# A change to a kernel

A Trainium2 kernel in raw Bass. Each change is traced through the code before it is run; then its result is given, and at the end why.

## The inputs

From the reference program:

~~~python
D_MODEL = 1024
BATCH = 1
SEQ = 256
DEPTH = 2
DEC_BATCH = 8
DEC_SEQ = 8
PAST_LEN = 256
PAGE_SIZE = 128
MIX_W = D_MODEL // 2
HG_DK = 128
HG_HEADS = MIX_W // HG_DK
HG_DV = MIX_W // HG_HEADS
HG_CHUNK = 64
NSA_HD = 64
NSA_HEADS = MIX_W // NSA_HD
NSA_KV_HEADS = 2
NSA_GROUP = NSA_HEADS // NSA_KV_HEADS
KV_W = NSA_KV_HEADS * NSA_HD
CMP_BLOCK = 32
CMP_STRIDE = 16
SLC_BLOCK = 64
TOP_N = 16
WINDOW = 512
WIN_QBLOCK = 128
SLC_QBLOCK = 64
ROPE_THETA = 500000.0
ROPE_DIM = NSA_HD // 4
D_FF = ((8 * D_MODEL // 3) + 127) // 128 * 128
CONV_W = 3
N_BRANCH = 2
NORM_EPS = 1e-6
NEG_INF = -1e30
LB_FLOOR = 1e-30
FORCE_SCORE = 1e9
IN_SIZES = (MIX_W, MIX_W, MIX_W, MIX_W, MIX_W, KV_W, KV_W, KV_W, KV_W, KV_W, KV_W, 3 * NSA_HEADS, N_BRANCH * D_MODEL)
kernel_name = 'hgrn2_nsa_convffn_hybrid_step'
~~~

The reference program's inputs, by name, type and shape:

~~~text
x_prompt: float32 [1, 256, 1024]
x_sample: float32 [8, 8, 1024]
cache_cmp_kv: float32 [2, 20, 128, 2, 2, 64]
cache_slc_kv: float32 [2, 20, 128, 2, 2, 64]
cache_win_kv: float32 [2, 8, 256, 2, 2, 64]
state_hgrn: float32 [2, 8, 4, 128, 128]
state_conv: float32 [2, 8, 2, 2816]
page_table: int32 [8, 2]
norm_mix: float32 [2, 1024]
w_in: float32 [2, 1024, 5400]
hg_lower: float32 [2, 512]
hg_norm: float32 [2, 128]
cmp_pe: float32 [2, 2, 32, 64]
cmp_w1: float32 [2, 2, 32, 64, 64]
cmp_w2: float32 [2, 2, 64, 64]
w_branch: float32 [2, 2, 512, 1024]
w_out: float32 [2, 1024, 1024]
norm_ffn: float32 [2, 1024]
w_gate_up: float32 [2, 1024, 5632]
conv_w: float32 [2, 3, 2816]
conv_b: float32 [2, 2816]
w_down: float32 [2, 2816, 1024]
norm_final: float32 [1024]
~~~

## The kernel

This version passes the check below. Parts that the changes do not touch are left out, as marked.

~~~python
from contextlib import ExitStack
import concourse.bass as bass
from concourse import mybir
F32 = mybir.dt.float32
F32R = mybir.dt.float32r
I32 = mybir.dt.int32
ALU = mybir.AluOpType
ACT = mybir.ActivationFunctionType
AX = mybir.AxisListType
P = 128
D, DEPTH, SEQ, NSEQ, STEPS, PAST = 1024, 2, 256, 8, 8, 256
PAGE, NPAGE, POOLN = 128, 2, 20
MIX, HH, HD = 512, 4, 128
NH, KVH, GRP, ND = 8, 2, 4, 64
KD = D // P
SMP = NSEQ * STEPS
T = SEQ + SMP
DFF = 2816
NJ = DFF // P
JPB = 2
NCB = 15
NCS = NSEQ + 1
CHUNK = 64
NEG = -1e30
EPS = 1e-6
SCALE = ND ** -0.5
C_HQ, C_HF, C_HI, C_HG, C_NQ, C_KC, C_KS, C_GT, C_MG = 0, 512, 1024, 1536, 2048, 2560, 2816, 3328, 3352
TM = [P, P, SMP]
LEVELS = [0, 1, 2, 4, 8, 16, 32]
# ... lines 30 to 40 left out
DMAS.update(par=7, cmp=2 * NSEQ, w_kvc=2, w_cmp=4, kv0=4 * NPAGE + 4, kv1=4 * NPAGE + 4, st0=2, st1=2, br0=3,
            br1=3)
# ... lines 43 to 64 left out
UNIT_COLS = 2048
# ... lines 66 to 77 left out
def ax_plan():
# ... lines 79 to 85 left out
    for n in range(4):
        out += level_plan(2 * n)
        out += [(f"sc{n}_{r}", "V") for r in range(GRP)] + [(f"scc{n}", "V")]
        out += turned(n - 1) if n else []
        out += level_plan(2 * n + 1) if 2 * n + 1 < len(LEVELS) else []
        out += [("gsel0", "V"), ("gsel1", "V")] if n == 0 else []
    out += [(f"krt{h}", "AV"[h % 2]) for h in range(HH)]
    for hb in range(2):
        out += [(f"skt{hb}_{x}", "AV"[x % 2]) for x in range(4)]
        out += turned(3) if hb == 0 else []
        out += [(f"ds{c}", "V") for c in (2 * hb, 2 * hb + 1)]
# ... lines 97 to 105 stand in the diff
    out += [(f"cv{n}", "V") for n in range(6)]
    return out + [(f"dn1_{m}", "V") for m in range(4)]
def level_plan(k):
    return [(f"lv{k}", "V")] + ([(f"lvs{k}", "V")] if LEVELS[k] < STEPS else [])
MM_PLAN, AX_PLAN = mm_plan(), ax_plan()
class Banks:
    def __init__(self, plan, banks, full, emptied):
        self.no = {name: n for n, (name, _) in enumerate(plan)}
        self.plan, self.banks, self.full, self.emptied = plan, banks, full, emptied
    def bank(self, name):
        return self.banks[self.no[name] % len(self.banks)]
    def filled(self, name):
        return self.full, self.no[name] + 1
    def emptied_at(self, name):
        n = self.no[name]
        who = self.plan[n][1]
        return self.emptied[who], sum(1 for _, e in self.plan[:n + 1] if e == who)
# ... lines 123 to 125 left out
class Steps:
    def __init__(self, eng):
        self.eng, self.count, self.last = eng, {}, None
    def up(self, sem):
        self.count[sem.name] = self.count.get(sem.name, 0) + 1
        self.last = (sem, self.count[sem.name])
        return sem, 1
    def settled(self):
        return self.last
CONST = {}
# ... lines 136 to 142 stand in the diff
NFIRST = CONST["perm"][1]
def hybrid_step(nc, x_prompt, x_sample, cache_cmp, cache_slc, cache_win, state_hgrn, state_conv, page_table, norm_mix,
                w_in, hg_lower, hg_norm, cmp_pe, cmp_w1, cmp_w2, w_branch, w_out, norm_ffn, w_gate_up, conv_w, conv_b,
                w_down, norm_final, consts, y_p, y_s, cmp_p, cmp_s, slc_p, slc_s, win_p, win_s, hg_p, hg_s, cv_p,
                cv_s):
    ctx = ExitStack()
    with ctx:
        def sb(name, cols, dt=F32):
            return ctx.enter_context(nc.sbuf_tensor(name, [P, cols], dt))
# ... lines 152 to 157 left out
        hT = sb("hT", KD * T)[:, :].rearrange("p (k t) -> p k t", k=KD)
        cst_all = sb("consts", NCONST)
        mixb_at = (nc.sbuf_base + 31) // 32 * 32
        mixb = sb("mixb", 14592)
# ... lines 162 to 165 left out
        oN = work[:, 0:4 * T].rearrange("p (m t) -> p m t", m=4)
# ... lines 167 to 177 left out
        prm = sb("prm", 160)
# ... lines 179 to 187 left out
        smb = [sb(f"sm{n}", 16) for n in range(2)]
# ... lines 189 to 192 left out
        epsb = sb("epsb", 1)
        pages = sb("pages", 16, I32)
        def con(name, rows=P):
            a, b = CONST[name]
            return cst_all[0:rows, a:b]
        ident, ones = con("ident"), con("ones")
        def part(buf, at, cols):
            return buf[:, at:at + cols]
# ... lines 201 to 216 stand in the diff
        oN_low = part(work_r, 0, 4 * T).rearrange("p (m t) -> p m t", m=4)
        m_low = nc.alloc_sbuf_tensor_at("merged_low", [P, KD * T], F32R, offset=attb_at)[:, :].rearrange(
            "p (k t) -> p k t", k=KD)
        act_r = nc.alloc_sbuf_tensor_at("act_parts", [P, 2 * NJ * T], F32R, offset=mixb_at)
        h_low = nc.alloc_sbuf_tensor_at("h_low", [P, KD * T], F32R, offset=hT_at)[:, :].rearrange(
            "p (k t) -> p k t", k=KD)
        h_high = part(work_r, 1280 + 2 * UNIT_COLS, KD * T).rearrange("p (k t) -> p k t", k=KD)
        oH_low, oH_high, oN_high = (part(act_r, at, 4 * T).rearrange("p (m t) -> p m t", m=4)
                                    for at in (0, 5120, 6400))
        m_high = part(act_r, 2560, KD * T).rearrange("p (k t) -> p k t", k=KD)
# ... lines 227 to 246 left out
        S1 = CHUNK
        def slot(b):
            s = BNO[b] % NSLOT
            return ring[:, s * SLOT:(s + 1) * SLOT]
# ... lines 251 to 257 left out
        def unit_high(u):
            b, _, n = SPLIT[u]
            at = 1280 + UNIT_COLS * (u % 2)
# ... lines 261 to 264 left out
        mmb = [ctx.enter_context(nc.psum_tensor(f"mm{n}", [P, 512], F32)) for n in range(4)]
# ... lines 266 to 271 left out
        def lsem(name):
            s = sem(name)
            first.setdefault("range", []).append(s)
            return s
        down_read = lsem("down_unit_read")
        kv_stored = lsem("keys_and_values_stored")
        on_hi, oh_hi, m_hi, m_lo = lsem("on_high"), lsem("oh_high"), lsem("merged_high"), lsem("merged_low_ready")
        on_ready = lsem("on_parts_ready")
        w_high, w_low, h_hi, h_lo = lsem("weights_high"), lsem("weights_low"), lsem("h_high"), lsem("h_low_ready")
        stored = lsem("outputs_stored")
        state_stored = [lsem("state_stored0"), lsem("state_stored1")]
        mm_full, mm_act, mm_dve = lsem("mm_full"), lsem("mm_emptied_by_act"), lsem("mm_emptied_by_dve")
        ax_full, ax_act, ax_dve = lsem("ax_full"), lsem("ax_emptied_by_act"), lsem("ax_emptied_by_dve")
        dve_step, act_step, pool_step = lsem("dve_step"), lsem("act_step"), lsem("pool_step")
        squares_dve, squares_act, rs_ready, h_ready = (lsem("squares_dve"), lsem("squares_act"), lsem("rs_ready"),
                                                       lsem("h_ready"))
        x_ready, squares_x = lsem("x_ready"), lsem("squares_of_new_x")
        prm_ready = lsem("params_ready")
        k_roped = lsem("k_roped")
        rows_ready = lsem("compressor_rows_ready")
        qraw_ready, q_ready, qs_ready = lsem("qraw_ready"), lsem("q_ready"), lsem("q_sample_ready")
        hid_ready, kraw_ready, kc_ready = lsem("hidden_ready"), lsem("kcmp_raw_ready"), lsem("kcmp_ready")
        sig_ready, mul_ready = lsem("sigmoid_ready"), lsem("hgrn_inputs_ready")
        ql_ready, kl_ready, r_done = lsem("q_level_ready"), lsem("k_level_ready"), lsem("r_updated")
# ... lines 296 to 302 stand in the diff
        glast_ready, cvo_ready, xin_in, y_ready = lsem("glast_ready"), lsem("cvo_ready"), lsem("x_in"), lsem("y_ready")
        reset = first["range"]
        nums = sorted(s.num for s in reset)
        assert nums == list(range(nums[0], nums[0] + len(nums)))
        MM = Banks(MM_PLAN, mmb, mm_full, {"A": mm_act, "V": mm_dve})
        AXR = Banks(AX_PLAN, axb, ax_full, {"A": ax_act, "V": ax_dve})
        down_units = [u for u, (b, _, _) in enumerate(SPLIT) if b[:2] == "dn"]
# ... lines 310 to 324 left out
        def landed_at(b, l):
            return landed[BNO[b] % NSLOT], l * SLOT_TOTAL[BNO[b] % NSLOT] + LANDED[b]
# ... lines 327 to 331 left out
        def _(sp):
# ... lines 333 to 461 left out
            def layer(lay, last):
                for n, b in enumerate(BLOCKS):
                    stores_before(b, lay)
                    if n + NSLOT < NBLK or not last:
                        if b == "cmp":
                            sp.wait_ge(rows_ready, NSEQ)
                        elif b in LAST_USE:
                            R = MM if LAST_USE[b] in MM.no else AXR
# ... lines 470 to 489 left out
        def _(pe):
            def begin(R, name):
                w = R.vacant(name)
                if w:
                    pe.wait_ge(*w)
                return R.bank(name)
            def mm(out, lhsT, rhs, start, stop):
                return nc.tensor.matmul(out, lhsT, rhs, start=start, stop=stop)
            def tr(out, in_):
                return nc.tensor.transpose(out, in_, ident[0:in_.shape[0], 0:in_.shape[0]])
            pe.wait_ge(first_consts_in, 16)
            pe.wait_ge(xin_in, 64)
            for k in range(KD + 1):
# ... lines 503 to 509 left out
                last.then_inc(ax_full, 1)
# ... lines 511 to 513 left out
            def norm(name, l_sq):
# ... lines 515 to 521 left out
                last.then_inc(ax_full, 1)
# ... lines 523 to 529 left out
            def square_sum(bank, k):
                pe.wait_ge(squares_x, k + 1)
                last = mm(bank[:, 0:T], ones, sq[:, k, :], k == 0, k == KD - 1)
                if k == KD - 1:
                    last.then_inc(ax_full, 1)
# ... lines 535 to 538 left out
            def split_tile(R, name, u, h, x_high, x_low, tile_ready=None):
                bank = begin(R, name)
                kn = SPLIT[u][2]
                for k in range(kn):
                    if tile_ready is not None:
                        pe.wait_ge(tile_ready[0], tile_ready[1] + k + 1)
                    last = split_products(bank[:, 0:T], unit_high(u)[:, k, h, :], unit_of(u, ring_r)[:, k, h, :],
                                          x_high[:, k, :], x_low[:, k, :], k == 0, k == kn - 1)
                last.then_inc(R.full, 1)
            def plain(w, c0):
                return lambda v, k: v[:, k, c0:c0 + P]
            def hgrn_values(i, l):
                if i == 0:
                    pe.wait_ge(*landed_at("w_hi", l))
                w = kt_of("w_hi", KD, 512)
                bank = begin(MM, f"hi{i}")
                for k in range(KD):
                    last = mm(bank[0:TM[i], :], hT[:, k, P * i:P * i + TM[i]], w[:, k, :], k == 0, k == KD - 1)
                last.then_inc(mm_full, 1)
            def out_gate(h, l):
                if h == 0:
# ... lines 560 to 570 stand in the diff
                    pe.wait_ge(*landed_at(mg, l))
                w = kt_of(mg, KD, 512)
                feature_tile(f"mg{'ab'[y]}{m}", w, plain(w, 256 * y + P * (m % 2)))
            def level(kk):
                m = LEVELS[kk]
                pe.wait_ge(ql_ready, kk + 1)
                pe.wait_ge(kl_ready, kk + 1)
                qs, ks = (qH, kH) if m == 0 else (qL, kL)
# ... lines 579 to 581 left out
                for h in range(HH):
                    for c in range(4):
                        at = (c // 2) * 256 + h * S1
                        last = mm(bank[64 * (c % 2):64 * (c % 2) + 64, at:at + S1], ks[:, h, S1 * c:S1 * c + S1],
                                  qs[:, h, S1 * c:S1 * c + S1], True, True)
                last.then_inc(ax_full, 1)
                if m < STEPS:
# ... lines 589 to 591 left out
                    last.then_inc(ax_full, 1)
            def scores(n):
# ... lines 594 to 596 left out
                for r in range(GRP):
# ... lines 598 to 601 left out
                    last.then_inc(ax_full, 1)
# ... lines 603 to 605 left out
                last.then_inc(ax_full, 1)
            def values(n):
# ... lines 608 to 610 left out
                for x in range(2 * (i + 1)):
# ... lines 612 to 615 left out
                    last.then_inc(ax_full, 1)
# ... lines 617 to 619 left out
                last.then_inc(ax_full, 1)
                bank = begin(AXR, f"ov{n}")
                out = bank[64 * g:64 * g + 64, :]
                pe.wait_ge(*AXR.emptied_at(f"tpc{n}"))
                pe.wait_ge(*AXR.emptied_at(f"tp{n}_{2 * i + 1}"))
# ... lines 625 to 629 left out
                last.then_inc(ax_full, 1)
            def sample_scores(n, hb, g):
# ... lines 632 to 637 left out
                last.then_inc(ax_full, 1)
# ... lines 639 to 671 left out
            def layer(l):
# ... lines 673 to 745 left out
                banks = [begin(AXR, "hidk"), begin(AXR, "hidv")]
# ... lines 747 to 753 left out
                for j in range(16):
                    for v in range(2):
                        rows = cmpT[:, v].rearrange("p g s t -> p (g s) t")[:, :, j:j + 8 * NCB - 7:8]
# ... lines 757 to 766 left out
                last.then_inc(ax_full, 1)
                bank = begin(AXR, "kcr")
                pe.wait_ge(kraw_ready, 1)
                mm(bank[:, 0:NCS * NCB], con("perm"), kraw.rearrange("p s n -> p (s n)"), True, True).then_inc(
                    ax_full, 1)
                for n in range(3):
# ... lines 773 to 777 left out
                    last.then_inc(ax_full, 1)
                for n in range(4):
                    level(2 * n)
                    if n == 0:
                        pe.wait_ge(q_ready, 4)
                        pe.wait_ge(*AXR.emptied_at("kt1"))
                        pe.wait_ge(*AXR.emptied_at("vc2"))
# ... lines 785 to 794 left out
                    if n == 0:
                        for hb in range(2):
                            bank = begin(AXR, f"gsel{hb}")
                            mm(bank[:, 0:24], con("sel", SMP)[:, P * hb:P * hb + P], gts[0:SMP, 2, :], True,
                               True).then_inc(ax_full, 1)
# ... lines 800 to 802 left out
                pe.wait_ge(kl_ready, len(LEVELS) + 1)
                for h in range(HH):
# ... lines 805 to 807 left out
                    last.then_inc(ax_full, 1)
                pe.wait_ge(qs_ready, 1)
                for hb in range(2):
                    pe.wait_ge(*landed_at(f"kv{hb}", l))
                    kv = slot(f"kv{hb}").rearrange("p (w s a c) -> p w s a c", w=2, s=4, a=2)
                    for x in range(4):
# ... lines 814 to 817 left out
                        last.then_inc(ax_full, 1)
# ... lines 819 to 821 left out
                    for c in (2 * hb, 2 * hb + 1):
                        bank = begin(AXR, f"ds{c}")
                        if c == 0:
                            pe.wait_ge(*AXR.emptied_at("krt3"))
                            pe.wait_ge(*AXR.emptied_at("krt2"))
                        rows = slice(64 * (c % 2), 64 * (c % 2) + 64)
# ... lines 828 to 830 left out
                        last.then_inc(ax_full, 1)
                    pe.wait_ge(*AXR.emptied_at(f"skt{hb}_3"))
                    pe.wait_ge(*AXR.emptied_at(f"skt{hb}_2"))
                    for g in range(KVH):
                        n = 4 + 2 * hb + g
                        sample_scores(n, hb, g)
                        merge_gate(2 * hb + g, 1, l)
                        if n < 7:
                            merge_gate(2 * hb + g + 1, 0, l)
# ... lines 840 to 874 stand in the diff
                        pe.wait_ge(w_low, u + 1)
                        if n == 0:
                            pe.wait_ge(on_ready if y else oh_ready, 1)
                        for m in range(4):
                            split_tile(AXR, f"br{'ab'[y]}{4 * n + m}", u, m, src, low)
                    if n == 0:
                        split_gates(6)
                        split_gates(7)
# ... lines 883 to 897 left out
                for u in down_units:
                    b, a, kn = SPLIT[u]
                    mh, n = int(b[2]), int(b[4:])
                    R = (MM, AXR)[mh]
                    if u == DNU + 2:
                        pe.wait_ge(glast_ready, 1)
                        for c in range(6):
# ... lines 905 to 907 left out
                            last.then_inc(ax_full, 1)
# ... lines 909 to 932 left out
            last.then_inc(ax_full, 1)
# ... lines 934 to 945 left out
        def _(sc):
            def A(out, in_, f, **kw):
                return nc.scalar.activation(out, in_, f, **kw)
# ... lines 949 to 959 left out
            def layer(l):
                st = Steps(sc)
                AB, MB = AXR.bank, MM.bank
                def take(R, name):
                    sc.wait_ge(*R.filled(name))
                    return R.bank(name)
# ... lines 966 to 997 left out
                for v, name in enumerate(("hidk", "hidv")):
                    rows = slice(64 * v, 64 * v + 64)
                    A(hbias[rows, 0:1], AB(name)[rows, 300:301], ACT.Copy).then_inc(*st.up(act_step))
                sc.wait_ge(*st.settled())
                for v, name in enumerate(("hidk", "hidv")):
                    rows = slice(64 * v, 64 * v + 64)
# ... lines 1004 to 1014 left out
                def merge_gate(m, y):
                    bank = take(MM, f"mg{'ab'[y]}{m}")
                    if m >= MGB and y:
                        sc.wait_ge(merged_ready, m - MGB + 1)
                    A(mgs[:, m % MGB, :] if y else merged[:, m, :], bank[:, 0:T], ACT.Sigmoid).then_inc(*st.up(mm_act))
                def merge_gates(m):
                    merge_gate(m, 0)
                    merge_gate(m, 1)
# ... lines 1023 to 1025 left out
                sc.wait_ge(*st.settled())
                sc.sem_inc(*st.up(ax_act))
                for n in range(3):
                    bank = take(AXR, f"vc{n}")
                    A(vc[0:NCB, 3 * n:3 * n + 3].rearrange("p s g d -> p (s g d)"), bank[0:NCB, 0:6 * ND],
                      ACT.Copy).then_inc(*st.up(ax_act))
                def turned(n):
                    for x in range(0, 2 * (UNITS[n][0] + 1), 2):
                        bank = take(AXR, f"tp{n}_{x}")
                        A(probT[:, x, :], bank[:, :], ACT.Copy).then_inc(*st.up(ax_act))
                    bank = take(AXR, f"tpc{n}")
                    A(probTc[0:NCB, :], bank[0:NCB, :], ACT.Copy).then_inc(*st.up(ax_act))
                for n, (i, g) in enumerate(UNITS):
# ... lines 1039 to 1044 left out
                    for r in range(GRP):
                        for w in range(2):
                            c = 4 * (w + 1) + r
                            last = A(prob[:, r, w, 0:nk], prob[:, r, w, 0:nk], ACT.Exp, bias=nm[:, c:c + 1],
                                     scale=SCALE, accum_out=sm[:, c:c + 1])
# ... lines 1050 to 1056 left out
                sc.wait_ge(ql_ready, len(LEVELS) + 1)
                for h in (0, 2):
                    bank = take(AXR, f"krt{h}")
                    A(krP[:, h].rearrange("p i d -> p (i d)"), bank[:, 0:256], ACT.Copy)
                    A(krS[0:SMP, h, :], bank[0:SMP, 256:384], ACT.Copy).then_inc(*st.up(ax_act))
                for hb in range(2):
                    for x in (0, 2):
                        bank = take(AXR, f"skt{hb}_{x}")
                        A(kvT[:, x // 2, 2 * (x % 2):2 * (x % 2) + 2, :].rearrange("p b t -> p (b t)"), bank[:, :],
                          ACT.Copy).then_inc(*st.up(ax_act))
# ... lines 1067 to 1070 left out
                    for g in range(KVH):
# ... lines 1072 to 1078 left out
                        for w in range(2):
                            last = A(sprob[:, w, :], AB(f"ssa{n}")[:, 256 * w:256 * w + 256], ACT.Exp,
                                     bias=nm[:, w + 1:w + 2], scale=SCALE, accum_out=sm[:, w + 1:w + 2])
                        last.then_inc(*st.up(exp_ready))
                        sc.wait_ge(*st.settled())
                        sc.sem_inc(ax_act, 2)
# ... lines 1085 to 1090 left out
                        A(snewT[0:NCB, 2, :], bank[0:NCB, 256:384], ACT.Copy).then_inc(*st.up(ax_act))
                def split(u):
                    if u == 0 or SPLIT[u][0] != SPLIT[u - 1][0]:
                        sc.wait_ge(*landed_at(SPLIT[u][0], l))
                        sc.sem_inc(spare, 1)
                    if u >= 2:
                        sc.wait_ge(*unit_read(u - 2))
                    A(unit_high(u), unit_of(u, ring), ACT.Copy).then_inc(*st.up(w_high))
                sc.wait_ge(*AXR.filled("ov7"))
# ... lines 1100 to 1122 stand in the diff
                        A(m_high[:, m, :], merged[:, m, :], ACT.Copy).then_inc(*st.up(m_hi))
                split(3)
                split(4)
                split(5)
                merged_high(0)
                merge_gates(6)
                split(6)
                merge_gates(7)
                split(7)
# ... lines 1132 to 1134 left out
                for m in range(KD):
                    sc.wait_ge(x_ready, m + 1)
                    A(sq[:, m, :], xT[:, m, :], ACT.Square).then_inc(*st.up(squares_x))
# ... lines 1138 to 1140 left out
                for k in range(KD):
                    sc.wait_ge(h_ready, KD + k + 1)
                    A(h_high[:, k, :], hT[:, k, :], ACT.Copy).then_inc(*st.up(h_hi))
                split(FFU + 1)
                for j in range(NJ):
# ... lines 1146 to 1158 left out
                    A(cv, bank[:, 0:T], ACT.Identity, bias=prm[:, 17 + j:18 + j],
                      scale=prm[:, 39 + 2 * NJ + j:40 + 2 * NJ + j]).then_inc(*st.up(mm_act))
# ... lines 1161 to 1164 left out
                sc.wait_ge(*st.settled())
# ... lines 1166 to 1170 left out
        def _(ve):
# ... lines 1172 to 1174 left out
            for k in range(KD + 1):
                ve.wait_ge(ax_full, k + 1)
# ... lines 1177 to 1180 left out
            ve.wait_ge(*st.settled())
            def link(ins):
                ins.then_inc(*st.up(dve_step))
                ve.wait_ge(*st.settled())
# ... lines 1185 to 1205 left out
            def layer(l):
                st = Steps(ve)
                def link(ins):
                    ins.then_inc(*st.up(dve_step))
                    ve.wait_ge(*st.settled())
                def take(R, name):
                    ve.wait_ge(*R.filled(name))
                    return R.bank(name)
# ... lines 1214 to 1383 left out
                for h in (1, 3):
                    bank = take(AXR, f"krt{h}")
                    V.tensor_copy(krP[:, h].rearrange("p i d -> p (i d)"), bank[:, 0:256])
                    V.tensor_copy(krS[0:SMP, h, :], bank[0:SMP, 256:384]).then_inc(*st.up(ax_dve))
                unit_scale(3)
                for hb in range(2):
                    for x in (1, 3):
                        bank = take(AXR, f"skt{hb}_{x}")
                        V.tensor_copy(kvT[:, x // 2, 2 * (x % 2):2 * (x % 2) + 2, :].rearrange("p b t -> p (b t)"),
                                      bank[:, :]).then_inc(*st.up(ax_dve))
# ... lines 1394 to 1396 left out
                    for c in (2 * hb, 2 * hb + 1):
                        bank = take(AXR, f"ds{c}")
                        if c == 0:
                            V.tensor_copy(sP[:, 0].rearrange("p h v -> p (h v)"), bank[:, :]).then_inc(*st.up(s_ready))
                        else:
                            for h in range(HH):
                                end = pH[:, h, S1 * c + S1 - 1:S1 * c + S1]
# ... lines 1404 to 1406 left out
                        ve.wait_ge(*st.settled())
                        ve.sem_inc(*st.up(ax_dve))
                    for g in range(KVH):
# ... lines 1410 to 1435 left out
                        for b in range(4):
                            t0 = SEQ + STEPS * (4 * hb + b)
                            last = V.tensor_copy(oN[64 * g:64 * g + 64, :, t0:t0 + STEPS],
                                                 bank[64 * g:64 * g + 64, 32 * b:32 * b + 32].rearrange(
                                                     "p (r s) -> p r s", r=GRP))
                        last.then_inc(*st.up(ax_dve))
                def split(u):
                    ve.wait_ge(w_high, u + 1)
                    V.tensor_tensor(unit_of(u, ring_r), unit_of(u, ring), unit_high(u).bitcast(F32),
# ... lines 1445 to 1487 stand in the diff
                def gated(y, n):
                    for m in range(4 * n, 4 * n + 4):
                        ve.wait_ge(mm_act, 17 + 2 * m + 2)
                        bank = take(AXR, f"br{'ab'[y]}{m}")
                        buf = mgs[:, m % MGB, :] if y else merged[:, m, :]
                        V.tensor_tensor(buf, bank[:, 0:T], buf, ALU.mult).then_inc(*st.up(ax_dve))
# ... lines 1494 to 1509 left out
                for m in range(KD):
                    bank = take(MM, f"wo{m}")
                    V.tensor_tensor(xT[:, m, :], xT[:, m, :], bank[:, 0:T], ALU.add).then_inc(*st.up(x_ready))
                    ve.wait_ge(*st.settled())
# ... lines 1514 to 1517 left out
                for k in range(KD + 2):
# ... lines 1519 to 1521 left out
                    if k >= 2:
                        ve.wait_ge(h_hi, k)
                        low(h_low[:, k - 2, :], hT[:, k - 2, :], h_high[:, k - 2, :], h_lo)
                split(FFU + 1)
                for j in range(NJ):
# ... lines 1527 to 1545 left out
                    ve.wait_ge(*st.settled())
# ... lines 1547 to 1549 left out
                for u in range(DNU + 1, len(SPLIT)):
                    if u == DNU + 3:
                        for n in range(6):
# ... lines 1553 to 1555 left out
                            ve.wait_ge(*st.settled())
                            ve.sem_inc(*st.up(ax_dve))
                    split(u)
                    if u == DNU + 10:
                        for m in range(4):
                            bank = take(MM, f"dn0_{m}")
                            V.tensor_tensor(xT[:, m, :], xT[:, m, :], bank[:, 0:T], ALU.add).then_inc(*st.up(x_ready))
# ... lines 1563 to 1582 left out
        def _(po):
            G = nc.gpsimd
            def clear(count):
                po.wait_ge(arrived, count)
                po.sem_inc(spare, 1)
                po.sem_clear(range(nums[0], nums[-1] + 1))
                po.sem_inc(cleared, 1)
            po.wait_ge(consts_in, 32)
            clear(3)
            def layer(l):
                st = Steps(po)
                def link(ins):
                    ins.then_inc(*st.up(pool_step))
                    po.wait_ge(*st.settled())
# ... lines 1597 to 1599 left out
                po.wait_ge(*landed_at("cmp", l))
                po.sem_inc(spare, 1)
                for q in range(NSEQ):
                    pair_rows(q, slot("cmp").rearrange("p (s a c) -> p s a c", s=NSEQ, a=2)[:, q])
                po.wait_ge(mm_act, 3)
                pair_rows(NSEQ, ctok[:, 0:2, :])
                for i in range(3):
                    n = TM[i]
                    po.wait_ge(mm_act, 3 + i + 1)
# ... lines 1609 to 1619 left out
                    po.sem_inc(*st.up(k_roped))
                po.wait_ge(squares_dve, 1)
                po.wait_ge(*AXR.filled("norm1"))
                link(G.memset(rH[:, :, :], 1.0))
                po.wait_ge(q_ready, 4)
# ... lines 1625 to 1627 left out
                po.wait_ge(mul_ready, 2 * HH)
                po.sem_inc(*st.up(kl_ready))
                for kk in range(1, len(LEVELS)):
                    m = LEVELS[kk]
                    if m == 1:
                        po.sem_inc(*st.up(kl_ready))
                    else:
                        if m > 2:
                            po.wait_ge(*AXR.filled(f"lvs{kk - 1}" if LEVELS[kk - 1] < STEPS else f"lv{kk - 1}"))
                        ts = T if m < STEPS else SEQ
                        G.tensor_tensor(kL[:, :, 0:ts], kH[:, :, 0:ts], rH[:, :, 0:ts], ALU.mult).then_inc(
                            *st.up(kl_ready))
                    po.wait_ge(*st.settled())
                    if kk > 1:
                        po.wait_ge(p_done, kk - 1)
# ... lines 1643 to 1647 left out
                    else:
                        for h in range(HH):
                            r = rH[:, h, 0:SEQ].rearrange("p (n u m) -> p n u m", u=2, m=m)
                            p_ = pH[:, h, 0:SEQ].rearrange("p (n u m) -> p n u m", u=2, m=m)
                            last = G.tensor_tensor(r[:, :, 0, :], r[:, :, 0, :],
                                                   p_[:, :, 1, m - 1:m].to_broadcast([P, SEQ // (2 * m), m]), ALU.mult)
                        link(last)
                    po.sem_inc(*st.up(r_done))
                po.wait_ge(*AXR.filled(f"lv{len(LEVELS) - 1}"))
                G.tensor_tensor(kL[:, :, :], kH[:, :, :], rH[:, :, :], ALU.mult).then_inc(*st.up(kl_ready))
                po.wait_ge(*st.settled())
# ... lines 1659 to 1670 stand in the diff
                        *st.up(merged_ready))
                po.wait_ge(*MM.filled("wo7"))
                for n in range(2):
                    G.memset(gext[n][:, 0:2], 0.0)
                for j in range(NJ + 1):
                    gx = gext[j % 2]
                    if j < NJ:
                        if j >= 2:
                            po.wait_ge(conv_ready, j - 1)
                        G.tensor_copy(gx[:, 2 + SEQ:GX].rearrange("p (b s) -> p b s", b=NSEQ)[:, :, 0:2],
                                      cstT[:, j, :].rearrange("p (b w) -> p b w", b=NSEQ)).then_inc(*st.up(pre_ready))
                    if j:
                        gp = gext[(j - 1) % 2]
                        po.wait_ge(mm_act, 33 + j)
# ... lines 1685 to 1688 left out
                po.sem_inc(glast_ready, 1)
# ... lines 1690 to 1692 left out
def shape_constants(np):
    out = np.zeros((P, NCONST), np.float32)
    def put(name, v):
        a, b = CONST[name]
        v = np.asarray(v, np.float32)
        out[:v.shape[0], a:b] = v.reshape(v.shape[0], -1)
# ... lines 1699 to 1711 left out
    def table(pos):
# ... lines 1713 to 1716 left out
        return np.tile(c, (2, 1)), np.tile(s, (2, 1))
# ... lines 1718 to 1726 left out
    end = np.arange(NCB) * 16 + 31
# ... lines 1728 to 1732 left out
    put("newneg", np.stack([np.where((key[None, :] // 8 == 4 * hb + b4[:, None]) & (key[None, :] % 8 <= s[:, None]), 0,
                                     NEG) for hb in range(2)], 1))
    ks, qs = np.arange(P)[:, None] % CHUNK, np.arange(CHUNK)[None, :]
    lev = []
    for m in LEVELS:
        if m == 0:
            lev.append(ks == qs)
        else:
            lev.append((ks // (2 * m) == qs // (2 * m)) & (ks % (2 * m) < m) & (qs % (2 * m) >= m))
# ... lines 1742 to 1748 stand in the diff
        "norm_mix", "w_in", "hg_lower", "hg_norm", "cmp_pe", "cmp_w1", "cmp_w2", "w_branch", "w_out", "norm_ffn",
        "w_gate_up", "conv_w", "conv_b", "w_down", "norm_final"]
_KV = (2, KVH, ND)
_OUTS = [(1, SEQ, D), (NSEQ, STEPS, D), (DEPTH, 1, SEQ) + _KV, (DEPTH, NSEQ, STEPS) + _KV, (DEPTH, 1, SEQ) + _KV,
         (DEPTH, NSEQ, STEPS) + _KV, (DEPTH, 1, SEQ) + _KV, (DEPTH, NSEQ, PAST) + _KV, (DEPTH, 1, HH, HD, HD),
         (DEPTH, NSEQ, HH, HD, HD), (DEPTH, 1, 2, DFF), (DEPTH, NSEQ, 2, DFF)]
def kernel(**inputs):
    import numpy as np
# ... lines 1757 to 1772 left out
~~~

## The check

Each version is built for the chip and then run in the instruction-level simulator with its race detector on. The run must end, and the outputs must be finite and agree with the reference within bounds. A version can fail by a data race, a semaphore race, a deadlock, NaN or inf, wrong values, a read of memory that it has not written, or a refusal by the build. The simulator fills memory that was never written with NaN and refuses most reads of bytes that still belong to an earlier tile.

## Change 1, to the kernel above

~~~diff
--- before.py
+++ after.py
@@ -97,9 +97,11 @@
         for g in range(KVH):
             n = 4 + 2 * hb + g
             out += [(f"ssa{n}", "A"), (f"ssb{n}", "A"), (f"tps{n}", "V"), (f"tpn{n}", "A"), (f"ov{n}", "V")]
+    out += [("op0", "V"), ("op1", "V"), ("os0", "V"), ("os1", "V")]
     for h in range(HH):
-        out += [(f"o{h}", "V"), (f"oo{h}", "V"), (f"dsa{h}", "V"), (f"dsb{h}", "V")]
-    out += [(f"on{h}", "A") for h in range(HH)]
+        if h == 2:
+            out += [(f"xt{x}", "V") for x in range(HH)]
+        out += [(f"dsa{h}", "V"), (f"dsb{h}", "V")]
     for n in range(2):
         out += [(f"br{x}{m}", "V") for x in "ba" for m in range(4 * n, 4 * n + 4)]
     out += [("norm2", "A")]
@@ -136,7 +138,7 @@
 _at = 0
 for _name, _w in (("ident", P), ("ones", P), ("perm", P), ("cosq", T), ("sinq", T), ("cosk", 48), ("sink", 48),
                   ("ccmp", NCB), ("scmp", NCB), ("causal", 2 * P), ("cneg", 2 * NCB), ("c01", 2 * NCB),
-                  ("newneg", 2 * SMP), ("level", 7 * CHUNK), ("sel", 2 * P), ("seqrow", NSEQ), ("rrow", GRP)):
+                  ("newneg", 2 * SMP), ("level", 7 * CHUNK), ("sel", 2 * P), ("seqrow", 4), ("rrow", GRP)):
     CONST[_name] = (_at, _at + _w)
     _at += _w
 NCONST = _at
@@ -201,16 +203,18 @@
         def heads(at):
             return part(mixb, at, HH * T).rearrange("p (h t) -> p h t", h=HH)
         qH, kH, pH, rH, qL, kL = (heads(1280 * n) for n in range(6))
-        oS, sqH, rsH, sgq, oH = rH, kH, qL, kL, qH
+        sgq, oH = kL, qH
+        qL_flat = part(mixb, 5120, 1280 + 32)
+        oX = part(mixb, 2560, 2048).rearrange("p (x h v) -> p x h v", x=4, h=HH)
         qraw = qL
         vH = part(mixb, 7680, 3 * MIX).rearrange("p (i c) -> p i c", i=3)
         acc = part(mixb, 9216, 3 * 256).rearrange("p (i h t) -> p i h t", i=3, h=HH)
         gH = heads(9984)
         krP = part(mixb, 0, HH * 2 * P).rearrange("p (h i d) -> p h i d", h=HH, i=2)
-        krS = part(mixb, 1280 * 5, HH * P).rearrange("p (h d) -> p h d", h=HH)
+        krS = part(mixb, 14080, HH * P).rearrange("p (h d) -> p h d", h=HH)
         craw = part(mixb, 7680, NCS * 512).rearrange("p (s c) -> p s c", s=NCS)
         sP = part(mixb, 11520, 4 * 512).rearrange("p (c h v) -> p c h v", c=4, h=HH)
-        vX = part(mixb, 13568, NSEQ * P).rearrange("p (b v) -> p b v", b=NSEQ)
+        vX = [part(mixb, at, 4 * P).rearrange("p (b v) -> p b v", b=4) for at in (13568, 4608)]
         sq = part(mixb, 0, KD * T).rearrange("p (k t) -> p k t", k=KD)
         ring_r = nc.alloc_sbuf_tensor_at("ring_low", [P, NSLOT * SLOT], F32R, offset=ring_at)
         work_r = nc.alloc_sbuf_tensor_at("work_parts", [P, 7936], F32R, offset=work_at)
@@ -296,7 +300,8 @@
         p_done = lsem("p_updated")
         max_ready, exp_ready, scaled = lsem("max_ready"), lsem("exp_ready"), lsem("probs_scaled")
         vx_ready, s_ready, sn_ready = lsem("vx_ready"), lsem("state_ready"), lsem("new_state")
-        sqo_ready, rso_ready, oh_ready = lsem("o_squares"), lsem("o_rs"), lsem("oh_parts_ready")
+        sqo_ready, decayed, oh_ready = lsem("o_squares"), lsem("state_decayed"), lsem("oh_parts_ready")
+        sums_ready, rso_ready = lsem("o_square_sums"), lsem("o_rs")
         oh_raw = lsem("oh_raw")
         merged_ready, pre_ready, conv_ready, gelu_ready, act_ready = (
             lsem("merged_ready"), lsem("prefix_ready"), lsem("conv_ready"), lsem("gelu_ready"), lsem("act_ready"))
@@ -560,11 +565,67 @@
                     pe.wait_ge(*landed_at("w_hg", l))
                 w = kt_of("w_hg", KD, 512)
                 feature_tile(f"hg{h}", w, plain(w, P * h))
-            def split_gates(m):
+            def split_gate(m, y):
                 u = m - 4 if m < 6 else m - 2
                 pe.wait_ge(w_low, u + 1)
+                split_tile(MM, f"mg{'ab'[y]}{m}", u, y, h_high, h_low)
+            def split_gates(m):
+                split_gate(m, 0)
+                split_gate(m, 1)
+            def inner_part(bank, c, h):
+                rows = slice(64 * (c % 2), 64 * (c % 2) + 64)
+                return mm(bank[rows, P * h:P * h + P], acc[rows, c // 2, h, :], vH[rows, c // 2, P * h:P * h + P], h == 0,
+                          c == 0 and h == HH - 1)
+            def state_part(bank, c, h):
+                rows = slice(64 * (c % 2), 64 * (c % 2) + 64)
+                return mm(bank[rows, P * h:P * h + P], qL[:, h, S1 * c:S1 * c + S1], sP[:, c - 1, h, :], False,
+                          h == HH - 1)
+            def prompt_outputs():
+                banks = [begin(AXR, "op0"), begin(AXR, "op1")]
+                for h in range(HH):
+                    inner_part(banks[0], 0, h)
+                    inner_part(banks[1], 3, h)
+                for h in range(HH):
+                    inner_part(banks[0], 1, h)
+                    inner_part(banks[1], 2, h)
+                for h in range(HH):
+                    last = state_part(banks[0], 1, h)
+                    state_part(banks[1], 2, h)
+                last.then_inc(ax_full, 1)
+                for h in range(HH):
+                    last = state_part(banks[1], 3, h)
+                last.then_inc(ax_full, 1)
+            def sample_outputs(l):
                 for y in range(2):
-                    split_tile(MM, f"mg{'ab'[y]}{m}", u, y, h_high, h_low)
+                    bank = begin(AXR, f"os{y}")
+                    for h in range(HH):
+                        if y == 0 and h % 2 == 0:
+                            pe.wait_ge(*landed_at(f"st{h // 2}", l))
+                        s0 = slot(f"st{h // 2}")[:, 0:2048].rearrange("p (h b v) -> p h b v", h=2, b=NSEQ)
+                        for j in range(4):
+                            at = h * T + SEQ + STEPS * (4 * y + j)
+                            mm(bank[32 * j:32 * j + 32, P * h:P * h + P], qL_flat[:, at:at + 32], s0[:, h % 2, 4 * y + j, :],
+                               h == 0, False)
+                    for h in range(HH):
+                        for j in range(4):
+                            at = STEPS * (4 * y + j)
+                            last = mm(bank[32 * j:32 * j + STEPS, P * h:P * h + P], acc[0:SMP, 2, h, at:at + STEPS],
+                                      vH[0:SMP, 2, P * h:P * h + P], False, h == HH - 1)
+                    last.then_inc(ax_full, 1)
+            def state_deltas(h):
+                pe.wait_ge(vx_ready, h + 1)
+                for y in range(2):
+                    bank = begin(AXR, f"ds{'ab'[y]}{h}")
+                    rows = slice(32 * y, 32 * y + 32)
+                    mm(bank[:, :], krS[rows, h, :], vX[h % 2][rows].rearrange("p b v -> p (b v)"), True,
+                       True).then_inc(ax_full, 1)
+            def outputs_turned():
+                pe.wait_ge(*AXR.emptied_at("os1"))
+                for h in range(HH):
+                    bank = begin(AXR, f"xt{h}")
+                    for x in range(4):
+                        last = tr(bank[:, P * x:P * x + P], oX[:, x, h, :])
+                    last.then_inc(ax_full, 1)
             def merge_gate(m, y, l):
                 mg = f"mg{m // 2}"
                 if m % 2 == 0 and y == 0:
@@ -840,35 +901,17 @@
                         sample_values(n, hb, g)
                 pe.wait_ge(s_ready, 3)
                 pe.wait_ge(ql_ready, len(LEVELS) + 1)
-                for h in range(HH):
-                    if h % 2 == 0:
-                        pe.wait_ge(*landed_at(f"st{h // 2}", l))
-                    s0 = slot(f"st{h // 2}")[:, 0:2048].rearrange("p (h b v) -> p h b v", h=2, b=NSEQ)
-                    for c in (0, 2, 4, 1, 3):
-                        if c < 2:
-                            bank = begin(AXR, ("o", "oo")[c] + str(h))
-                        rows = slice(64 * (c % 2), 64 * (c % 2) + 64)
-                        cols = slice(S1 * c, S1 * c + S1)
-                        last = mm(bank[:, cols], vH[rows, c // 2, P * h:P * h + P], acc[rows, c // 2, h, :], True, c == 0)
-                        if 1 <= c <= 3:
-                            last = mm(bank[:, cols], sP[:, c - 1, h, :], qL[:, h, cols], False, True)
-                        for b in range(NSEQ if c == 4 else 0):
-                            cols = slice(SEQ + STEPS * b, SEQ + STEPS * (b + 1))
-                            last = mm(bank[:, cols], s0[:, h % 2, b, :], qL[:, h, cols], False, b == NSEQ - 1)
-                        if c >= 3:
-                            last.then_inc(ax_full, 1)
-                    pe.wait_ge(vx_ready, h + 1)
-                    for y, name in enumerate((f"dsa{h}", f"dsb{h}")):
-                        bank = begin(AXR, name)
-                        mm(bank[:, :], krS[0:SMP, h, :], vX[0:SMP, 4 * y:4 * y + 4, :].rearrange("p b v -> p (b v)"),
-                           True, True).then_inc(ax_full, 1)
+                prompt_outputs()
+                sample_outputs(l)
                 pe.wait_ge(h_lo, 1)
                 split_gates(4)
-                for h in range(HH):
-                    bank = begin(AXR, f"on{h}")
-                    pe.wait_ge(sqo_ready, h + 1)
-                    mm(bank[:, 0:T], ones, sqH[:, h, :], True, True).then_inc(ax_full, 1)
-                split_gates(5)
+                state_deltas(0)
+                state_deltas(1)
+                split_gate(5, 0)
+                outputs_turned()
+                split_gate(5, 1)
+                state_deltas(2)
+                state_deltas(3)
                 for n in range(2):
                     for y, src, low in ((1, oN_high, oN_low), (0, oH_high, oH_low)):
                         u = 4 * n + 3 - y
@@ -1100,23 +1143,24 @@
                 sc.wait_ge(kv_stored, 16 * 6)
                 A(h_high, hT, ACT.Copy).then_inc(*st.up(h_hi))
                 split(0)
+                sc.wait_ge(kl_ready, len(LEVELS) + 1)
+                nc.scalar.preload_act_table_set("natural_log_exp_and_others")
+                for x, name in enumerate(("op0", "op1", "os0", "os1")):
+                    bank = take(AXR, name)
+                    A(oX[:, x].rearrange("p h v -> p (h v)"), bank[:, :], ACT.Square, scale=HD ** -0.5).then_inc(
+                        *st.up(sqo_ready))
+                sc.wait_ge(sums_ready, 1)
+                A(smb[1][:, :], smb[1][:, :], ACT.Ln, bias=epsb[:, 0:1]).then_inc(*st.up(act_step))
+                sc.wait_ge(*st.settled())
+                A(smb[1][:, :], smb[1][:, :], ACT.Exp, scale=-0.5).then_inc(*st.up(rso_ready))
                 split(1)
-                sc.wait_ge(kl_ready, len(LEVELS) + 1)
-                for h in range(HH):
-                    sc.wait_ge(*AXR.emptied_at(f"oo{h}"))
-                    A(sqH[:, h, :], oS[:, h, :], ACT.Square).then_inc(*st.up(sqo_ready))
-                sc.wait_ge(*AXR.filled(f"dsb{HH - 1}"))
+                merge_gates(4)
                 A(oN_high, oN, ACT.Copy).then_inc(*st.up(on_hi))
-                merge_gates(4)
-                for h in range(HH):
-                    bank = take(AXR, f"on{h}")
-                    A(rsH[:, h, :], bank[:, 0:T], ACT.Ln, bias=epsb[:, 0:1], scale=1.0 / HD).then_inc(*st.up(ax_act))
-                sc.wait_ge(*st.settled())
-                A(rsH[:, :, :], rsH[:, :, :], ACT.Exp, scale=-0.5).then_inc(*st.up(rso_ready))
                 split(2)
+                merge_gate(5, 0)
                 sc.wait_ge(oh_raw, 1)
                 A(oH_high, oH, ACT.Copy).then_inc(*st.up(oh_hi))
-                merge_gates(5)
+                merge_gate(5, 1)
                 def merged_high(n):
                     for m in range(4 * n, 4 * n + 4):
                         sc.wait_ge(merged_ready, m + 1)
@@ -1445,43 +1489,54 @@
                                     ALU.subtract).then_inc(*st.up(w_low))
                 def low(out, in_, high, sem):
                     V.tensor_tensor(out, in_, high.bitcast(F32), ALU.subtract).then_inc(*st.up(sem))
-                ve.wait_ge(r_done, len(LEVELS) + 1)
-                for h in range(HH):
-                    s0 = slot(f"st{h // 2}")[:, 0:2048].rearrange("p (h b v) -> p h b v", h=2, b=NSEQ)
-                    bank = take(AXR, f"o{h}")
-                    for c in (0, 2):
-                        V.tensor_copy(oS[:, h, S1 * c:S1 * c + S1], bank[:, S1 * c:S1 * c + S1])
-                    V.tensor_copy(oS[:, h, SEQ:T], bank[:, SEQ:T]).then_inc(*st.up(ax_dve))
-                    bank = take(AXR, f"oo{h}")
-                    for c in (1, 3):
-                        last = V.tensor_copy(oS[:, h, S1 * c:S1 * c + S1], bank[:, S1 * c:S1 * c + S1])
-                    last.then_inc(*st.up(ax_dve))
-                    for y, name in enumerate((f"dsa{h}", f"dsb{h}")):
-                        bank = take(AXR, name)
-                        for b in range(4):
-                            q = 4 * y + b
-                            end = pH[:, h, SEQ + STEPS * q + STEPS - 1:SEQ + STEPS * q + STEPS]
-                            last = V.scalar_tensor_tensor(s0[:, h % 2, q, :], s0[:, h % 2, q, :], end,
-                                                          bank[:, P * b:P * b + P], ALU.mult, ALU.add)
-                        last.then_inc(*st.up(ax_dve))
+                def output_sums(x):
+                    ve.wait_ge(sqo_ready, x + 1)
+                    last = V.tensor_reduce(smb[1][:, 4 * x:4 * x + 4], oX[:, x], AX.X, ALU.add)
+                    if x == 3:
+                        last.then_inc(*st.up(sums_ready))
+                def output_rows(x, name):
+                    bank = take(AXR, name)
+                    rms = smb[1][:, 4 * x:4 * x + 4]
+                    V.tensor_tensor(oX[:, x], bank[:, :].rearrange("p (h v) -> p h v", h=HH),
+                                    rms.unsqueeze(2).to_broadcast([P, HH, HD]), ALU.mult).then_inc(*st.up(ax_dve))
+                def new_states(h):
+                    ve.wait_ge(decayed, h + 1)
+                    s0 = slot(f"st{h // 2}")[:, 0:2048].rearrange("p (h b v) -> p h b v", h=2, b=NSEQ)[:, h % 2]
+                    for y in range(2):
+                        bank = take(AXR, f"ds{'ab'[y]}{h}")
+                        V.tensor_tensor(s0[:, 4 * y:4 * y + 4, :], bank[:, :].rearrange("p (b v) -> p b v", b=4),
+                                        s0[:, 4 * y:4 * y + 4, :], ALU.add).then_inc(*st.up(ax_dve))
                     ve.wait_ge(*st.settled())
                     ve.sem_inc(*st.up(sn_ready))
-                    if h == 0:
-                        ve.wait_ge(h_hi, 1)
-                        ve.wait_ge(*MM.filled("mgb3"))
-                        low(h_low, hT, h_high, h_lo)
-                    elif h < 3:
-                        split(h - 1)
-                    else:
-                        ve.wait_ge(on_hi, 1)
-                        low(oN_low, oN, oN_high, on_ready)
+                def outputs_gated(h):
+                    bank = take(AXR, f"xt{h}")
+                    gain = prm[:, 16:17]
+                    V.scalar_tensor_tensor(oH[:, h, 0:SEQ], bank[:, 0:SEQ], gain, gH[:, h, 0:SEQ], ALU.mult, ALU.mult)
+                    V.scalar_tensor_tensor(oH[:, h, SEQ:T].rearrange("p (b s) -> p b s", s=STEPS),
+                                           bank[:, SEQ:512].rearrange("p (b q) -> p b q", q=32)[:, :, 0:STEPS], gain,
+                                           gH[:, h, SEQ:T].rearrange("p (b s) -> p b s", s=STEPS), ALU.mult,
+                                           ALU.mult).then_inc(*st.up(ax_dve))
+                ve.wait_ge(h_hi, 1)
+                ve.wait_ge(*MM.filled("mgb3"))
+                low(h_low, hT, h_high, h_lo)
+                split(0)
+                for x in range(4):
+                    output_sums(x)
                 ve.wait_ge(rso_ready, 1)
-                link(V.scalar_tensor_tensor(oS[:, :, :].rearrange("p h t -> p (h t)"),
-                                            oS[:, :, :].rearrange("p h t -> p (h t)"), prm[:, 16:17],
-                                            rsH[:, :, :].rearrange("p h t -> p (h t)"), ALU.mult, ALU.mult))
-                link(V.tensor_tensor(oH[:, :, :], oS[:, :, :], gH[:, :, :], ALU.mult))
+                for x, name in enumerate(("op0", "op1", "os0", "os1")):
+                    output_rows(x, name)
+                split(1)
+                new_states(0)
+                new_states(1)
+                for h in range(HH):
+                    outputs_gated(h)
+                ve.wait_ge(*st.settled())
                 ve.sem_inc(*st.up(oh_raw))
+                ve.wait_ge(on_hi, 1)
+                low(oN_low, oN, oN_high, on_ready)
                 split(2)
+                new_states(2)
+                new_states(3)
                 ve.wait_ge(oh_hi, 1)
                 low(oH_low, oH, oH_high, oh_ready)
                 split(3)
@@ -1659,12 +1714,25 @@
                 po.sem_inc(*st.up(r_done))
                 po.sem_inc(*st.up(r_done))
                 po.wait_ge(mm_act, 17)
-                for h in range(HH):
-                    if h:
-                        po.wait_ge(*AXR.filled(f"dsb{h - 1}"))
-                    v = vH[0:SMP, 2, P * h:P * h + P].unsqueeze(1).to_broadcast([SMP, NSEQ, P])
-                    G.tensor_tensor(vX[0:SMP], v, con("seqrow", SMP).unsqueeze(2).to_broadcast([SMP, NSEQ, P]),
+                def values_by_sequence(h):
+                    if h >= 2:
+                        po.wait_ge(*AXR.filled(f"dsb{h - 2}"))
+                    v = vH[0:SMP, 2, P * h:P * h + P].unsqueeze(1).to_broadcast([SMP, 4, P])
+                    G.tensor_tensor(vX[h % 2][0:SMP], v, con("seqrow", SMP).unsqueeze(2).to_broadcast([SMP, 4, P]),
                                     ALU.mult).then_inc(*st.up(vx_ready))
+                def decay(h):
+                    s0 = slot(f"st{h // 2}")[:, 0:2048].rearrange("p (h b v) -> p h b v", h=2, b=NSEQ)[:, h % 2]
+                    end = pH[:, h, SEQ:T].rearrange("p (b s) -> p b s", s=STEPS)[:, :, STEPS - 1:STEPS]
+                    G.tensor_tensor(s0, s0, end.to_broadcast([P, NSEQ, HD]), ALU.mult).then_inc(*st.up(decayed))
+                values_by_sequence(0)
+                values_by_sequence(1)
+                po.wait_ge(*AXR.filled("os1"))
+                decay(0)
+                decay(1)
+                values_by_sequence(2)
+                decay(2)
+                values_by_sequence(3)
+                decay(3)
                 for m in range(KD):
                     po.wait_ge(*AXR.emptied_at(f"bra{m}"))
                     G.tensor_tensor(merged[:, m, :], merged[:, m, :], mgs[:, m % MGB, :], ALU.add).then_inc(
@@ -1742,7 +1810,7 @@
     put("level", np.stack(lev, 1))
     tok = np.arange(SMP)[:, None]
     put("sel", np.stack([(tok == (4 * hb + b4[None, :]) * 8 + s[None, :]) for hb in range(2)], 1))
-    put("seqrow", tok // 8 == np.arange(NSEQ)[None, :])
+    put("seqrow", tok % 32 // 8 == np.arange(4)[None, :])
     put("rrow", (q[:, None] % 32) // 8 == np.arange(GRP)[None, :])
     return out
 _INS = ["x_prompt", "x_sample", "cache_cmp_kv", "cache_slc_kv", "cache_win_kv", "state_hgrn", "state_conv", "page_table",
~~~

### Trace

1. Hunks, in the diff's order.
- AX_PLAN: `o/oo/on` go; `op0, op1, os0, os1` come, all "V", with `xt0..3` between the second and third pair of `dsa/dsb`.
- CONST: `seqrow` shrinks from 8 to 4 columns.
- Views: `oX` at mixb 2560 (2048 columns), `qL_flat` at 5120 (1312), `krS` moved to 14080, `vX` becomes two buffers at 13568 and 4608; `oS, sqH, rsH` removed.
- Semaphores: `decayed` and `sums_ready` added.
- PE: `prompt_outputs`, `sample_outputs`, `state_deltas`, `outputs_turned`, `split_gate`.
- ACT: squares into `oX`, Ln and Exp on `smb[1]`, new gate order.
- DVE: sums, row scaling, state addition, gated outputs.
- Pool: `values_by_sequence`, `decay`.
- Host: `seqrow` holds `tok % 32 // 8`.

2. Plan order. PE issues op0, op1, os0, os1, dsa0, dsb0, dsa1, dsb1, xt0..3, dsa2, dsb2, dsa3, dsb3, then br; the plan lists the same. DVE empties op and os in `output_rows`, then `new_states(0)`, `new_states(1)`, xt, `new_states(2)`, `new_states(3)`: also the same. ACT only reads the op and os banks. Its increment `sqo_ready` is awaited by `output_sums` as x + 1 before DVE touches those banks, so the two readers of one bank are ordered.

3. Are the accumulation flags sound? In op0, c = 0 fills partitions 0 to 63 with start only at h = 0. h = 1..3 use other columns whose bits were just cleared, so they overwrite. c = 1 does the same on partitions 64 to 127, in other quadrants, and `state_part` adds onto set bits. The Trainium skill's PSUM page describes exactly this idiom: one `first_mm` per bank and quadrant, with disjoint columns. In os0, each j starts its own quadrant at h = 0, and the 8-row products add on top. This holds.

4. Is `qL_flat` in range? Its last slice has h = 3, y = 1, j = 3: at = 960 + 256 + 56 = 1272, ending at 1304, below 1312. Columns 1280 to 1303 are the head of `kL` (mixb 6400). Pool's last `kL` write raises `kl_ready` to 8, and PE has `pe.wait_ge(kl_ready, len(LEVELS) + 1)` earlier. Rows 8 to 31 of each group hold finite unused values, and `outputs_gated` takes only `[:, :, 0:STEPS]`.

5. Moved views. `krS` spans 14080 to 14592, the end of mixb. `vX[0]` spans 13568 to 14080, after `sP`, which ends at 13568. `vX[1]` spans 4608 to 5120, the tail of `rH`, and starts where `oX` ends. Space is exact, with no overlap among these. Token row 32y + 8b + s selects sequence 4y + b, so the `state_deltas` rows and `seqrow` agree. Reuse at h = 2 waits for `dsb0`, whose PE matmul follows `dsa0`.

6. What does `oX` lie on? `heads(1280 * n)` puts `pH` at 2560 to 3840 and `rH` at 3840 to 5120. `oX` covers 2560 to 4608: all of `pH` and most of `rH`. Earlier readers: the DVE `ds` steps read `pH[:, h, S1 * c + S1 - 1 ...]`, and before op0 PE waits `s_ready` 3, which covers c = 0 to 2, and `scaled` 8, which DVE raises after the c = 3 step. `rH` is last read for `kL`, and ACT waits `kl_ready` 8. Those readers are closed.

7. Does anything read `pH` later? Pool's new `decay` does: `end = pH[:, h, SEQ:T]...[:, :, STEPS - 1:STEPS]`. For h = 0 the sample columns are 2560 + 256 = 2816 to 2880; the elements read are 2823, 2831, ..., 2879. `oX[:, 0]` is 2560 to 3072, so all eight lie inside. h = 1 reads within 3136 to 3200 and h = 2 within 3456 to 3520, both in `oX[:, 1]` (3072 to 3584). h = 3 reads within 3776 to 3840, in `oX[:, 2]` (3584 to 4096).

8. What orders the two? ACT writes `A(oX[:, x]..., ACT.Square ...)` after `take(AXR, name)`; for x = 0 that is the filling of op0. Nothing there waits for `decayed`. Pool runs `po.wait_ge(*AXR.filled("os1"))` before `decay(0)`. op0 is filled before os1, so ACT is released first. PE's os matmuls do not wait on `sqo_ready`, so the os1 count carries no knowledge of ACT's square either. Neither engine waits for the other.

9. Could a bank wait order them by accident? `begin(AXR, "os1")` waits only for the previous occupant of its bank. With four `mmb` banks of the eight in PSUM, at most four remain for AX, and the `axb` line is left out. With four banks, that occupant is ov7 or older, so ACT's op0 square is not ordered before Pool. If the ring were shorter, the wait would put ACT's write first, and Pool would then multiply the state by squares instead of the decay. Neither direction protects the old `pH` value.

10. DVE adds a second writer: `output_rows` writes `oX[:, x]` after `rso_ready`, again without waiting for `decayed`. DVE's first `decayed` wait is in `new_states(0)`, after all four row writes. So Pool's reads of `pH` for h = 2 and 3 are unordered with that write as well. The removed DVE code read `pH` in the state update, while `oS` sat on `rH` and `sqH` on `kH`, so `pH` stayed intact.

11. Remaining places. Waits: `split_gate(5, 0)` needs `w_low` 2 from DVE `split(1)`, which needs ACT `split(1)` after the Exp; ACT is released by `sums_ready`. `dsa0` needs op0 emptied, which precedes `split(1)`. `decay(2)` sits behind `dsb0`, which PE reaches without it. No cycle appears. `outputs_turned` waits for os1 to be emptied, which covers every `oX` write. ACT's `oN_high` at 6400 comes after `merge_gates(4)`, behind PE's `qL_flat` reads.

12. Weighing. The deciding fault is ACT's square (and DVE's row write) into `oX` against Pool's `decay` reading the same bytes as `pH`, with no semaphore between them. A race detector should meet this in the first layer. Wrong `hg_s` states would follow only if the run continued to the comparison. Forecast: a data race in SBUF.

Verdict before the run: it fails with a data race (chance of passing: 4 in 100).

### Result

The version failed with a data race.

~~~text
RaceCondition: Single-core race (core 0)
WRITE(mixb) without proper synchronization with prior op READ(mixb) which is Pool instruction #71, but this WRITE is only synchronized with Pool instructions through #68.
Prior Instruction I-7296 :  PL TensorTensor wait:S[ax_full]>=118 out=[dt.float32@ring_set+8192:[[16384, 128], [1, 1024]]] in=[dt.float32@ring_set+8192:[[16384, 128], [1, 1024]], dt.float32@mixb_set+2823:[[14592, 128], [8, 8], [0, 128]]] op=AluOpType.mult  update:S[state_decayed]++1
Current Instruction I-5467 : ACT Activation wait:S[ax_full]>=115 out=[dt.float32@mixb_set+2560:[[14592, 128], [1, 512]]] in=[dt.float32@ax2_set:[[512, 128], [1, 512]], 0, 0.08838834764831845, 0] func=ActivationFunctionType.Square  update:S[o_squares]++1
~~~

## Trying a fix

Steps 7 and 8 found this fault. The message's WRITE is ACT's op0 square at mixb 2560, released at `ax_full` 115; its READ is Pool's `decay` at 2823, released at 118. A repair must complete all four decays before that write. Pool must therefore not hold `decay(2)` behind `dsb0`, which needs op0 emptied.

~~~diff
--- before.py
+++ after.py
@@ -1146,4 +1146,5 @@
                 sc.wait_ge(kl_ready, len(LEVELS) + 1)
                 nc.scalar.preload_act_table_set("natural_log_exp_and_others")
+                sc.wait_ge(decayed, HH)
                 for x, name in enumerate(("op0", "op1", "os0", "os1")):
                     bank = take(AXR, name)
@@ -1730,8 +1731,8 @@
                 decay(0)
                 decay(1)
+                decay(2)
+                decay(3)
                 values_by_sequence(2)
-                decay(2)
                 values_by_sequence(3)
-                decay(3)
                 for m in range(KD):
                     po.wait_ge(*AXR.emptied_at(f"bra{m}"))
~~~

Four `decayed` counts order every `pH` read before ACT's squares, and DVE's row writes follow those through `rso_ready`. The new risk is a deadlock, but the decays need only os1, and op0 to os1 take four banks without emptying one another: 115 on `ax2` fits a ring of four. The two value products still wait for dsb0 and dsb1. A second fault in the rearranged buffers, or one in left-out code, remains possible. Chance of passing: 82 in 100.

The patched version passed the check.

The pass bears out the missing order between ACT and Pool; the patched version was not run on a chip. The patch cures the fault but adds more order than needed. The try's "must complete all four decays before that write" is false: the op0 square meets only h = 0, and no row of `pH` needed later lies under the os1 square. Given up is the overlap of squares and decays. Moving `oX` off `pH` would be another repair, if mixb has 2048 columns free at that point.

## Why change 1 failed

The rule, from the message and the check: a write needs a path of semaphore waits, direct or through other engines, from an earlier read of the same bytes by another engine. Before the change `oS` and `sqH` lay off `pH`, so its late read needed no wait from those writes. A chip could be harmed too: the Trainium skill's architecture overview calls unsynchronized access by independent engines a real hazard. If the square lands first, the state is scaled by squares instead of decays (not run).

The trace in hindsight. The forecast was right. Steps 6 to 8 decided it. Two side claims are false, one in step 9 and one in step 10; neither changes the forecast.

Step 9 rested on the left-out `axb` line. The message settles it: op0 is fill 115, so index 114, and lies in `ax2`; 114 % 4 is 2 while 114 % 3 is 0, so the ring has four banks, and the race report rules out an accidental ordering by the bank wait. Step 9's shorter-ring case is false: os1 would then wait for op0 to be emptied by `output_rows`, which waits through `rso_ready` for the square of os1 itself, and that is a deadlock. The "dsa0 needs op0 emptied" part of step 11 rests on the same four-bank count.

Step 10's second writer, DVE's `output_rows`, is likely a race as well with the reads for h = 0 and 1, but is not named in the message. For h = 2 and 3 step 10 is wrong: `decay(2)` and `decay(3)` come after the fills of dsb0 and dsb1, which take over the banks of op1 and os1, so the bank wait puts them after the row writes they meet. They would read overwritten factors in a fixed order, which is wrong values and not a race. A wait on `decayed` alone, with Pool's order kept, could not have mended that: counting `decay(2)` before the squares would close a cycle through dsb0. The patched version avoids both, since all four decays now need no fill later than os1. The pass also settles the deadlock, bank-sharing and view doubts for the simulator.

To carry over. When a change lays a new view over a buffer, as `oX` on `pH`, or moves a read of it to another engine, as `decay` does, check that each write through a view of those bytes is ordered after every read that still needs the old value. Two engines that both wait on fills by PE are not thereby ordered with each other.
